# A change to a kernel

A Trainium2 kernel in raw Bass. Each change is traced through the code before it is run; then its result is given, and at the end why.

## The inputs

From the reference program:

~~~python
D_MODEL = 1024
BATCH = 1
SEQ = 256
DEPTH = 1
CHUNK = 64
Q_BLOCK = 128
SB_HEADS = 8
SB_HEAD_DIM = D_MODEL // SB_HEADS
SB_WIDTH = SB_HEADS * SB_HEAD_DIM
RET_HEADS = 4
RET_KEY_DIM = D_MODEL // RET_HEADS
RET_VAL_DIM = D_MODEL // RET_HEADS
RET_QK_WIDTH = RET_HEADS * RET_KEY_DIM
RET_WIDTH = RET_HEADS * RET_VAL_DIM
ROPE_BASE = 10000.0
EPS = 1e-6
SPLIT_SIZES = (SB_WIDTH, SB_WIDTH, SB_WIDTH, SB_WIDTH,
               RET_QK_WIDTH, RET_QK_WIDTH, RET_WIDTH, RET_WIDTH,
               D_MODEL, D_MODEL)
IN_COLS = sum(SPLIT_SIZES)
SPLIT_POINTS = tuple(int(v) for v in np.cumsum(SPLIT_SIZES)[:-1])
MLA_HEADS = 8
QK_NOPE = 64
QK_ROPE = 32
QK_HEAD = QK_NOPE + QK_ROPE
V_HEAD = 64
Q_LORA = 256
KV_LORA = 128
ROPE_THETA = 10000.0
RWKV_HEADS = 8
RWKV_HEAD = 64
RWKV_DIM = RWKV_HEADS * RWKV_HEAD
DECAY_LORA = 64
AAA_LORA = 64
GATE_LORA = 128
GN_EPS = 64e-5
PEER_HEADS = 8
N_KEYS = 128
N_EXPERTS = N_KEYS * N_KEYS
D_KEY = 256
HALF_KEY = D_KEY // 2
TOPK = 16
def setup_inputs(seed=0):
    out = dict(first_inputs(seed))
    for name, value in second_inputs(seed + 1).items():
        if name != "x":
            out[name + "_2"] = value
    return out
def setup_inputs(seed=0):
    import zlib
    import numpy as np
    out = dict(_drawn_inputs(seed))
    spreads = {}
    factors = {'b_merge': 8.0,
     'sb_q_gain': 8.0,
     'sb_k_gain': 8.0,
     'ret_out_gain': 3.529,
     'norm_mix_2': 5.083,
     'q_a_norm_2': 64.0,
     'w_uq_2': 17.644,
     'kv_a_norm_2': 64.0,
     'q_norm_2': 64.0,
     'k_norm_2': 64.0,
     'w_decay_up_2': 64.0,
     'w_aaa_up_2': 3.545,
     'aaa_base_2': 5.002,
     'k_k_2': 64.0,
     'k_a_2': 7.525,
     'r_k_2': 4.091,
     'ln_x_w_2': 64.0,
     'ln_x_b_2': 200.0,
     'norm_ffn_2': 39.168,
     'w_ukv_2': 5.022,
     'w_o_mla_2': 4.987,
     'decay_base_2': 8.0,
     'w_query_2': 8.0,
     'sub_keys1_2': 8.0,
     'sub_keys2_2': 8.0,
     'expert_down_2': 8.0,
     'expert_up_2': 8.0}
    for name, (base, spread) in spreads.items():
        noise = np.random.default_rng([zlib.crc32(name.encode()), seed]).standard_normal(out[name].shape)
        drawn = base * np.exp(spread * noise) if base else spread * noise
        out[name] = __import__('jax').numpy.asarray(drawn.astype(out[name].dtype))
    for name, factor in factors.items():
        out[name] = (out[name] * factor).astype(out[name].dtype)
    return out
~~~

## The kernel

This version passes the check below. Parts that the changes do not touch are left out, as marked.

~~~python
from contextlib import ExitStack
import numpy as np
import concourse.bass as bass
from concourse import mybir
from concourse.alu_op_type import AluOpType as ALU
F32 = mybir.dt.float32
I32 = mybir.dt.int32
U32 = mybir.dt.uint32
F32R = mybir.dt.float32r
ACT = mybir.ActivationFunctionType
AX = mybir.AxisListType.X
P = 128
S = 256
TT = S // P
D = 1024
KT = D // P
CW = 512
EPS = 1e-6
SB_H, SB_D = 8, 128
RET_H, RET_D, CHUNK = 4, 256, 64
MLA_H, NOPE, ROPE, VH, QH = 8, 64, 32, 64, 96
# ... lines 22 to 29 left out
Q_, K_, V_, G_, RQ, RK, RV, RG, M1, M2 = range(10)
# ... lines 31 to 71 left out
    at, where = 0, {}
# ... lines 73 to 78 left out
        self.used, self.at = [0] * 8, {}
    def use(self, key, b):
        assert key not in self.at, key
        self.at[key] = (b, self.used[b])
# ... lines 83 to 86 left out
        self.eng, self.sem, self.n = eng, sem, 0
    def settle(self, instruction):
        instruction.then_inc(self.sem, 1)
        self.n += 1
        self.eng.wait_ge(self.sem, self.n)
# ... lines 92 to 94 left out
def program(nc, ctx, I, out):
    pe, v, a, g, sp = nc.tensor, nc.vector, nc.scalar, nc.gpsimd, nc.sync
    def sem(name):
        return ctx.enter_context(nc.semaphore(name))
    psum = Banks()
    full = [sem(f"bank{b}_full") for b in range(8)]
    free = [sem(f"bank{b}_free") for b in range(8)]
    v_own, a_own, g_own = Own(v, sem("vector_own")), Own(a, sem("scalar_own")), Own(g, sem("pool_own"))
    tokens_in = [sem("tokens0_in"), sem("tokens1_in")]
    start_in, first_in, merge_in, mod_in = sem("start_in"), sem("first_in"), sem("merge_in"), sem("mod_in")
    second_in, third_in, peer_in = sem("second_in"), sem("third_in"), sem("peer_in")
    x_out, x_in, out_done = sem("x_out"), sem("x_in"), sem("out_done")
# ... lines 107 to 126 stand in the diff
    mod_out = [sem(f"mod_out{j}") for j in range(2)]
    sb_squared, sb_summed, sb_rooted, sb_gated = sem("sb_squared"), sem("sb_summed"), sem("sb_rooted"), sem("sb_gated")
# ... lines 129 to 156 left out
    cursor = [(nc.sbuf_base + 63) // 64 * 64]
    def carve(name, *shape, dt=F32):
        n = int(np.prod(shape)) * 4
        t = nc.alloc_sbuf_tensor_at(name, [P, *shape], dt, offset=cursor[0])
        cursor[0] += (n + 31) // 32 * 32
        assert cursor[0] <= nc.sbuf_usable_end, (name, cursor[0])
        return t.ap()
    bank = [ctx.enter_context(nc.psum_tensor(f"bank{b}", [P, CW], F32)).ap() for b in range(8)]
    def fill(key, b):
        b, n = psum.use(key, b)
        if n:
            pe.wait_ge(free[b], n)
        return bank[b]
    def filled(key):
        return full[psum.at[key][0]]
    def emptied(key):
        return free[psum.at[key][0]]
    def held(eng, key):
        b, n = psum.at[key]
        eng.wait_ge(full[b], n + 1)
        return bank[b]
    def clear(eng, key):
        b, n = psum.at[key]
        eng.wait_ge(free[b], n + 1)
    side_next, block_next = [0], [0]
# ... lines 182 to 184 left out
    ident = carve("ident", P)
    hT_at = cursor[0]
    hT = carve("hT", KT, S)
    hT_flat = hT.rearrange("p k n -> p (k n)")
    slot_at = cursor[0]
    slot = [carve(f"slot{j}", KT * CW) for j in range(2)]
    stat = carve("stat", 192)
# ... lines 192 to 198 stand in the diff
    zeros = carve("zeros", CW)
    persistent_top = cursor[0]
    def table(name):
        src, where = (I["first"], I["first_at"]) if name in I["first_at"] else (I["second"], I["second_at"])
        at, n = where[name]
        return src[:, at:at + n]
    w_in, w_in2, w_ada, mod_dram = I["w_in"][0], I["w_in_2"][0], I["w_ada_2"][0], I["mod_dram"]
# ... lines 206 to 216 left out
    def half_view(h):
        return slot[h // 2 % 2][:, h % 2 * (KT // 2) * CW:(h % 2 + 1) * (KT // 2) * CW].rearrange("p (k n) -> p k n", k=KT // 2)
# ... lines 219 to 231 left out
    P1 = carve("P1", TT, 10, D)
# ... lines 233 to 238 left out
    w_high_at = {h: h % 3 for h in range(40)}
    w_high_at.update({40 + n: (1, 2, 0, 3)[n % 4] for n in range(12)})
    w_low = []
# ... lines 242 to 255 stand in the diff
    ret_T = [carve(f"ret_T{j}", 2, 2, TT * P) for j in range(2)]
    ret_w = [carve(f"ret_w{j}", 3 * P) for j in range(2)]
    cursor[0] = work_top
# ... lines 259 to 265 stand in the diff
    cursor[0] = hT_at
    h_lo = carve("h_lo", KT, S)
# ... lines 268 to 273 left out
    cursor[0] = persistent_top
# ... lines 275 to 293 left out
    kpe = carve("kpe", TT, 1, ROPE)
    tmp = carve("tmp", TT, MLA_H * P)
# ... lines 296 to 307 stand in the diff
    Qv = Qm.rearrange("p t (h d) -> p t h d", h=MLA_H)
    KVv = KVm.rearrange("p t (h d) -> p t h d", h=MLA_H)
# ... lines 310 to 315 left out
    cursor[0] = block2_top
# ... lines 317 to 325 left out
    cursor[0] = mla_weights
    alpha, u0 = carve("alpha", TT, RD), carve("u0", TT, RD)
    cursor[0] = mu_at
# ... lines 329 to 337 left out
    cursor[0] = temps
    AT, BT, D1, D2, XI, YI, T1_ = (carve(n, TT, RH, RN) for n in ("AT", "BT", "D1", "D2", "XI", "YI", "T1_"))
    cursor[0] = temps
# ... lines 341 to 360 left out
    cursor[0] = slot_at + 4 * KT * CW
    up_low = [carve(f"up_low{j}", D) for j in range(4)]
    cursor[0] = hT_at
    hT_low = carve("hT_low", KT, S)
    cursor[0] = lasting_top
# ... lines 366 to 375 left out
    cursor[0] = gelu_at
    A_low = [carve(f"A_low{n}", S) for n in range(N_KEYS)]
    for j, at in enumerate((4 * 4 * D, 5 * 4 * D, 0, 4 * D)):
        cursor[0] = lasting_top + at
# ... lines 380 to 384 left out
    cursor[0] = gelu_at + 4 * KEPT * S
# ... lines 386 to 400 left out
    cursor[0] = gelu_at
# ... lines 402 to 417 left out
        block_next[0] = (b + 1) % 4
        sums = fill(key, b)[:, 0:w.shape[2]]
# ... lines 420 to 423 left out
    def pe_three(o, lhs, lhs_high, rhs, rhs_high, start, stop):
        pe.matmul(o, lhsT=lhs_high.bitcast(F32R), rhs=rhs_high.bitcast(F32R), start=start, stop=False,
                  skip_group_check=True)
        pe.matmul(o, lhsT=lhs_high.bitcast(F32R), rhs=rhs.bitcast(F32R), start=False, stop=False,
                  skip_group_check=True)
        return pe.matmul(o, lhsT=lhs.bitcast(F32R), rhs=rhs_high.bitcast(F32R), start=False, stop=stop,
                         skip_group_check=True)
# ... lines 431 to 444 stand in the diff
                             half == 0 and k == 0, half == 1 and k == KT // 2 - 1)
            if half:
                m.then_inc(filled(key), 1)
            elif t == 1:
                m.then_inc(half_done, 1)
    def pe_block(name, lhs, t, part=0, parts=1):
# ... lines 451 to 453 left out
        w = chunk_view(name)
# ... lines 455 to 466 stand in the diff
        for qk in range(2):
# ... lines 468 to 470 left out
    def pe_sb_score(i, j):
# ... lines 472 to 504 left out
    def pe_ret_weigh(i, j):
# ... lines 506 to 510 left out
        pe.matmul(o[:, RET_D:], lhsT=w[:, T1], rhs=x[1], start=False, stop=True).then_inc(filled(("reto", i, j)), 1)
    def pe_first_block():
        pe.wait_ge(start_in, 48)
        for t in range(TT):
            pe_features("h1", P1[:, :, Q_, :], 0, t)
# ... lines 516 to 522 stand in the diff
                    step(i, 0)
                    step(i, 1)
            for i in range(2):
                step = {2: pe_ret_turn, 3: pe_ret_score, 4: pe_ret_weigh}.get(x - RET[i])
                if step:
                    step(i, 0)
                    step(i, 1)
            if x == 39:
# ... lines 531 to 545 stand in the diff
                    clear(pe, ("oaT", 2 * t))
# ... lines 547 to 591 left out
    def pe_mla():
# ... lines 593 to 601 left out
        for t in range(TT):
# ... lines 603 to 609 stand in the diff
# ... lines 610 to 616 left out
        for i in range(2):
            for q, step in enumerate((None, pe_mla_turn, pe_mla_score, pe_mla_keys)):
# ... lines 619 to 624 stand in the diff
# ... lines 625 to 627 left out
    def pe_rwkv():
        for j, n in ((3, 256), (1, CW), (0, CW), (2, CW)):
            for t in range(TT):
                clear(pe, ("rw", j, 0, t))
                b = side(("shift", j, t))
                at = slice(MLA_IN + j * CW, MLA_IN + j * CW + n)
                m = pe.matmul(b[:, 0:n], lhsT=shift, rhs=P2[:, t, at], start=True, stop=(t == 0))
# ... lines 635 to 640 stand in the diff
            for w in range(2):
                pe.transpose(b[0:64, w * P:(w + 1) * P], x[:, 64 * w:64 * w + 64], ident)
            pe.transpose(b[:, 2 * P:3 * P], x[:, 2 * 64:], ident).then_inc(filled(("ldT", t)), 1)
# ... lines 644 to 896 left out
    def v_rstd(dst, sums, count):
        v.wait_ge(count[0], count[1])
        v_own.settle(v.reciprocal(dst, sums))
    def v_norm(tmp, base, t):
# ... lines 901 to 909 stand in the diff
                clear(v, key)
                v.tensor_tensor(to, to, over_tokens(bias, 4 * k, 4), ALU.add).then_inc(h_biased, 1)
# ... lines 912 to 943 stand in the diff
# ... lines 944 to 946 left out
            v_low(lo[at], b.rearrange("p (k n) -> p k n", k=4), hi[at]).then_inc(emptied((tag, k)), 1)
# ... lines 948 to 999 left out
    def v_project(c, t):
        if c < 16:
            v_take(("in", c, 0, t), P1c[:, t, c * CW:(c + 1) * CW])
# ... lines 1003 to 1009 stand in the diff
    def v_first_block():
        for k, x in enumerate((1.0, EPS, GN_EPS)):
            v.memset(col[:, k:k + 1], x).then_inc(constants_set, 1)
        v.memset(zeros, 0.0).then_inc(zeros_set, 1)
        for t in range(TT):
            v.wait_ge(tokens_in[t], 16)
# ... lines 1016 to 1029 stand in the diff
                    step(i, 0)
                    step(i, 1)
            for i in range(2):
# ... lines 1033 to 1037 left out
                step = {2: v_ret_turn, 3: v_ret_score}.get(q)
                if step:
                    step(i, 0)
                    step(i, 1)
# ... lines 1042 to 1055 stand in the diff
                v.wait_ge(ret_gated, 1)
# ... lines 1057 to 1063 left out
        at = slice(part * CW, (part + 1) * CW)
        key = name
# ... lines 1066 to 1079 left out
    def v_merge():
# ... lines 1081 to 1089 stand in the diff
        v.wait_ge(ret_squared, 1)
# ... lines 1091 to 1125 left out
        clear(v, ("out", 1, 0, 0))
# ... lines 1127 to 1138 stand in the diff
            v_rstd(r, r, (lat_rooted, j + 1))
# ... lines 1140 to 1195 left out
        for t, at in enumerate((slice(0, P), slice(P, 3 * P))):
# ... lines 1197 to 1208 left out
    def v_mla():
# ... lines 1210 to 1221 stand in the diff
        for half in range(2):
# ... lines 1223 to 1235 left out
        for dst, src, f, x, n, at in ((qh, Qv, 0, q_gain[:, 0:NOPE], NOPE, 0), (qh, Qv, 1, q_gain[:, NOPE:], ROPE, NOPE),
                                      (kh, KVv, 2, k_gain[:, 0:NOPE], NOPE, 0)):
# ... lines 1238 to 1248 left out
        v_take(("rw", 2, 0, 0), P2[:, 0, MLA_IN + 2 * CW:MLA_IN + 3 * CW])
# ... lines 1250 to 1260 stand in the diff
    def v_rwkv():
# ... lines 1262 to 1295 left out
        v.wait_ge(keys_decayed, 1)
# ... lines 1297 to 1302 stand in the diff
        for t in range(TT):
# ... lines 1304 to 1373 left out
    def v_mix():
# ... lines 1375 to 1391 left out
        for part in range(2):
# ... lines 1393 to 1398 stand in the diff
            v.tensor_tensor(aside2[:, 0, at], b, gt[:, at], ALU.mult).then_inc(emptied(("out2", c, 0, 0)), 1)
            clear(v, ("out2", c, 0, 0))
            v.tensor_tensor(X[:, 0, at], X[:, 0, at], aside2[:, 0, at], ALU.add).then_inc(x_half, 1)
        v_norm(peer_tmp, 4, 0)
# ... lines 1403 to 1416 stand in the diff
        v_high(hT_high, hT).then_inc(h_high_ready, 1)
# ... lines 1418 to 1432 left out
        sums = cand.rearrange("p o a b -> p o (a b)")
# ... lines 1434 to 1553 left out
    def a_load(dst, src, count):
        a.dma_start(dst, src, allow_slow_non_contiguous=True).then_inc(count, 16)
# ... lines 1556 to 1563 left out
    def a_root(dst, sums, n, eps_col, count):
        a.activation(dst, sums, ACT.Sqrt, bias=col[:, eps_col:eps_col + 1], scale=1.0 / n).then_inc(count, 1)
    def a_squares(tmp, base, t):
        a.activation(tmp[:, t, :], X[:, t, :], ACT.Square, accum_out=stat[:, t:t + 1]).then_inc(squared, 1)
        a.wait_ge(squared, base + t + 1)
# ... lines 1569 to 1578 stand in the diff
        for name, ap in (("cos", cos1), ("sin", sin1)):
# ... lines 1580 to 1587 left out
    def a_sb_squares():
# ... lines 1589 to 1591 left out
        for t in range(TT):
# ... lines 1593 to 1602 stand in the diff
            m = a.activation(sb_e[j], z[:, 0:3 * P], ACT.Abs)
# ... lines 1604 to 1607 left out
        for j in range(2):
            a.activation(sb_e[j], sb_e[j], ACT.Ln, bias=col[:, 0:1]).then_inc(sb_softplus, 1)
# ... lines 1610 to 1612 left out
    def a_ret_turn(i, j):
        b = held(a, ("retT", i, j, 1))
        a.copy(ret_T[j][:, 1, :, :], b.rearrange("p (h n) -> p h n", h=2)).then_inc(emptied(("retT", i, j, 1)), 1)
    def a_ret_weigh(i, j):
        o = held(a, ("reto", i, j))
        h = 2 * i + j
        a.copy(P1[:, :, RQ, h * RET_D:(h + 1) * RET_D], o.rearrange("p (t d) -> p t d", t=TT)
# ... lines 1620 to 1626 stand in the diff
    def a_turn_split(tag, hi):
        for k in range(4):
            b = held(a, (tag, k))
            at = (slice(None), slice(k % 2 * 4, k % 2 * 4 + 4), slice(k // 2 * P, (k // 2 + 1) * P))
            a.copy(hi[at].bitcast(F32R), b.rearrange("p (k n) -> p k n", k=4)).then_inc(turn_high, 1)
    def a_first_block():
        a.wait_ge(constants_set, 3)
        a.activation(cs[:, 0:1], col[:, 0:1], ACT.Sqrt)
# ... lines 1635 to 1650 stand in the diff
                a_take(("in", c, 0, 1), P1c[:, 1, c * CW:(c + 1) * CW])
            for i in range(4):
# ... lines 1653 to 1659 stand in the diff
                step = {2: a_ret_turn, 4: a_ret_weigh}.get(x - RET[i])
# ... lines 1661 to 1663 left out
            if x == 1:
# ... lines 1665 to 1673 stand in the diff
                        clear(a, ("in", c, 0, t))
                a.activation(P1[:, :, G_, :], P1[:, :, G_, :], ACT.Silu).then_inc(sb_gated, 1)
            if x == 33:
# ... lines 1677 to 1679 left out
                a.activation(P1[:, :, RG, :], P1[:, :, RG, :], ACT.Silu).then_inc(ret_gated, 1)
            if x == 28:
                a_merge_loads()
            if x == 36:
# ... lines 1684 to 1689 stand in the diff
        a_split(42)
        a_split(43)
        for t in range(TT):
            for c in range(16, 20):
                clear(a, ("in", c, 0, t))
            a.activation(P1[:, t, M1:M2 + 1, :], P1[:, t, M1:M2 + 1, :], ACT.Sigmoid).then_inc(merge_gated, 1)
# ... lines 1696 to 1717 left out
    def a_second_loads():
# ... lines 1719 to 1728 left out
        a_load(lora[0:64, 1, :], I["w_aaa_up_2"][0], second_in)
# ... lines 1730 to 1736 stand in the diff
        a_load(mu, I["mu_shift_2"][0].partition_broadcast(P), third_in)
# ... lines 1738 to 1752 left out
        for t, at in enumerate((slice(0, P), slice(P, 3 * P))):
# ... lines 1754 to 1829 left out
    def a_states():
# ... lines 1831 to 1838 left out
# ... lines 1839 to 1844 stand in the diff
        a_root(ys, ys, RN, 2, y_rooted)
# ... lines 1846 to 1924 left out
# ... lines 1925 to 1946 stand in the diff
        for j, n in ((3, 256), (1, CW), (0, CW), (2, CW)):
# ... lines 1948 to 1953 left out
            clear(g, ("upto", t))
# ... lines 1955 to 1960 stand in the diff
    def g_experts():
        g.wait_ge(zeroed, 16)
        for c in range(4):
            g.wait_ge(picks_ready, 3 * (c + 1))
            for h in range(PAIRS * c, PAIRS * (c + 1)):
                for t in range(TT):
# ... lines 1967 to 1969 left out
# ... lines 1970 to 1976 stand in the diff
        sp.dma_start(X[:, 0, :], I["x"][0, 0:P, :]).then_inc(tokens_in[0], 16)
        sp.dma_start(ident, table("ident")).then_inc(start_in, 16)
        sp.dma_start(X[:, 1, :], I["x"][0, P:, :]).then_inc(tokens_in[1], 16)
        sp.dma_start(gain1, I["norm_gain"][0].rearrange("(k p) -> p k", p=P),
# ... lines 1981 to 2019 stand in the diff
# ... lines 2020 to 2043 left out
    def s_experts():
# ... lines 2045 to 2052 left out
        for t in range(TT):
            sp.wait_ge(scattered[t][1], 16 * TOPK * PEER_H // 2)
# ... lines 2055 to 2058 left out
            s_up(p)
# ... lines 2060 to 2065 stand in the diff
                at = slice(half * CW, (half + 1) * CW)
                sp.wait_ge(scaled_ready, 2 * t + half + 1)
                sp.dma_start(out[0, t * P:(t + 1) * P, at], scaled[:, t, at]).then_inc(out_done, 16)
        sp.wait_ge(out_done, 16 * 4)
# ... lines 2070 to 2073 left out
def kernel(**inputs):
# ... lines 2075 to 2077 left out
    arrays, I = {}, {}
    def give(name, a):
        arrays[f"in_{name}_dram"] = a
        I[name] = nc.dram_tensor(f"in_{name}_dram", a.shape, mybir.dt.from_np(a.dtype), kind="ExternalInput").ap()
# ... lines 2082 to 2086 left out
    I["x_dram"] = nc.dram_tensor("x_dram", [S, D], F32, kind="Internal").ap()
    I["mod_dram"] = nc.dram_tensor("mod_dram", [1, 6 * D], F32, kind="Internal").ap()
# ... lines 2089 to 2091 left out
~~~

## The check

Each version is built for the chip and then run in the instruction-level simulator with its race detector on. The run must end, and the outputs must be finite and agree with the reference within bounds. A version can fail by a data race, a semaphore race, a deadlock, NaN or inf, wrong values, a read of memory that it has not written, or a refusal by the build. The simulator fills memory that was never written with NaN and refuses most reads of bytes that still belong to an earlier tile. The race detector takes semaphore waits and drains, with what follows from them, as order. Queue order serves between TensorE's matmuls and transposes, except in the row-tile case below; on another engine it does not order a compute instruction's write after an earlier compute instruction's read, whatever the distance. It also counts as data races, when nothing orders them, two engines on one PSUM bank and 32-partition quadrant, reads included; two matmuls from different row tiles of one tiling mode into one bank and quadrant; and two Pool instructions in which different Q7 cores both read or both write the same 16 partitions, the cores being counted from each operand's start partition. A wait on an engine's compute instruction covers its earlier compute instructions. Most reads of SBUF or PSUM bytes last written under another tensor's name are refused, padding included.

## Change 1, to the kernel above

~~~diff
--- before.py
+++ after.py
@@ -107,20 +107,20 @@
     chunk_in = [sem("slot0_in"), sem("slot1_in")]
     constants_set, silu_done = sem("constants_set"), sem("silu_done")
     squared, rooted, normed, h_biased = sem("squared"), sem("rooted"), sem("normed"), sem("h_biased")
-    AW = 256
-    SB, RET = [14 + 4 * i for i in range(4)], [30, 34]
-    ADA = (6, 18)
-    ada_at = {x: p for p, x in enumerate((1, 3, 5, 7, 11, 13))}
-    rows = [(5, 1, 0), (6, 0, 0), (8, 1, 1), (9, 0, 1), (12, 1, 2), (15, 1, 3), (16, 0, 2), (19, 1, 4), (21, 1, 5), (24, 1, 6),
-            (28, 1, 7), (30, 1, 8)]
-    row_at = {x: (n, who, m) for n, (x, who, m) in enumerate(rows)}
-    row_of = {(who, m): n for n, (x, who, m) in enumerate(rows)}
-    ada_load = {int((10.2 * (p - 1) + 8) / 6.7 + 3.99): p for p in range(2, ADA[1])}
-    ada_b_load = {rows[n - 2][0] + 6: n for n in range(2, len(rows))}
-    assert len(ada_load) == ADA[1] - 2 and len(ada_b_load) == len(rows) - 2
+    SB, RET = [12 + 5 * i for i in range(4)], [32, 35]
+    ada_at = {x: p for p, x in enumerate((1, 3, 5, 7, 11, 13, 14, 16, 18, 19, 21, 24, 26, 28, 29, 31))}
+    EARLY, PIECES = len(ada_at), 24
+    ada_x = list(ada_at)
+    row_at = {ada_x[2 * r + 1] + 1: r for r in range(EARLY // 2)}
+    row_x = list(row_at)
+    late_row = {(0, 0): 8, (0, 3): 9, (1, 1): 10}
+    mod_at = [g * D + h * CW for g in (0, 1, 3, 4, 2, 5) for h in range(2)]
+    ada_load = {ada_x[p] + 5: p + 2 for p in range(EARLY - 2)}
+    ada_b_load = {row_x[r] + 6: r + 2 for r in range(EARLY // 2 - 2)}
     SPLIT = 26
-    ada_in = [[sem(f"ada{who}{j}_in") for j in range(2)] for who in ("v", "g")]
-    ada_b_in, ada_summed = [sem(f"ada_b{j}_in") for j in range(2)], [sem("ada_summed_v"), sem("ada_summed_g")]
+    ada_in, ada_late_in = [sem(f"ada{j}_in") for j in range(2)], sem("ada_late_in")
+    ada_b_in, late_b_in, ada_summed = [sem(f"ada_b{j}_in") for j in range(2)], sem("late_b_in"), sem("ada_summed")
+    late_out, gt_in = sem("late_out"), sem("gt_in")
     half_in, half_done = [sem(f"half{j}_in") for j in range(4)], sem("half_done")
     w_high, w_low_made = sem("w_high"), sem("w_low_made")
     h_rounded, h_split, turn_high = sem("h_rounded"), sem("h_split"), sem("turn_high")
@@ -192,7 +192,7 @@
     col = carve("col", 3)
     cT, cs = carve("cT", KT), carve("cs", KT)
     gain1 = carve("gain1", KT)
-    modT = carve("modT", 8, KT)
+    modT = carve("modT", 6, KT)
     lasting_top = cursor[0]
     X = carve("X", TT, D)
     gt = carve("gt", D)
@@ -242,14 +242,14 @@
     h_hi = carve("h_hi", KT, S)
     w_hi = [carve(f"w_hi{j}", KT // 2, CW) for j in range(3)]
     work_top = cursor[0]
-    ada_w = [[P1[:, j, at:at + 2, :].rearrange("p g d -> p (g d)").rearrange("p (k n) -> p k n", k=KT) for j in range(2)]
-             for at in (RQ, M1)]
+    ada_w = [P1[:, j, M1:M2 + 1, :].rearrange("p g d -> p (g d)").rearrange("p (k n) -> p k n", n=CW) for j in range(2)]
+    ada_acc = [gt[:, j * CW:(j + 1) * CW] for j in range(2)]
+    h_raw = [P1[:, t, K_, :].rearrange("p (k n) -> p k n", k=KT) for t in range(TT)]
     sb_n = [carve(f"sb_n{j}", TT, 2, P) for j in range(2)]
     sb_T = [carve(f"sb_T{j}", 2, TT * P) for j in range(2)]
     sb_e = [carve(f"sb_e{j}", 3 * P) for j in range(2)]
     sb_p = [carve(f"sb_p{j}", 3 * P) for j in range(2)]
     sb_w = [carve(f"sb_w{j}", 3 * P) for j in range(2)]
-    ada_acc = [[carve(f"ada_acc{j}", 2 * AW) for j in range(2)], [gt[:, j * 2 * AW:(j + 1) * 2 * AW] for j in range(2)]]
     cursor[0] = work_top
     ret_t = [carve(f"ret_t{j}", TT, 2, P) for j in range(2)]
     ret_n = [carve(f"ret_n{j}", TT, 2, 2, P) for j in range(2)]
@@ -259,7 +259,7 @@
     oa_hi, oa_lo = carve("oa_hi", KT, S), carve("oa_lo", KT, S)
     w_hi.append(carve("w_hi3", KT // 2, CW))
     mod_rows = carve("mod_rows", P)
-    ada_b = [carve(f"ada_b{j}", 2 * AW) for j in range(2)]
+    ada_b = [carve(f"ada_b{j}", CW) for j in range(2)]
     for j in range(4):
         cursor[0] = slot_at + j * KT // 2 * CW * 4
         w_low.append(carve(f"w_low{j}", KT // 2, CW))
@@ -296,12 +296,15 @@
     Qm, KVm = carve("Qm", TT, MLA_H * QH), carve("KVm", TT, MLA_H * P)
     qh, kh = carve("qh", TT, MLA_H, QH), carve("kh", TT, MLA_H, QH)
     cs2 = carve("cs2", 4, TT * ROPE // 2)
-    ropet = [carve(f"ropet{j}", TT, MLA_H, ROPE // 2) for j in range(2)]
-    rope_c = carve("rope_c", TT, MLA_H, ROPE // 2)
     mla_i = [carve(f"mla_i{j}", TT, 2, QH) for j in range(4)]
     mla_T = [carve(f"mla_T{j}", 4, P) for j in range(4)]
     mla_s = [carve(f"mla_s{j}", 3 * P) for j in range(4)]
+    mla_w_at = cursor[0]
     mla_w = [carve(f"mla_w{j}", 3 * P) for j in range(4)]
+    ada_late, late_b = carve("ada_late", KT // 2, CW), ada_b[1]
+    cursor[0] = mla_w_at
+    ropet = [carve(f"ropet{j}", TT, MLA_H, ROPE // 2) for j in range(2)]
+    rope_c = carve("rope_c", TT, MLA_H, ROPE // 2)
     om = tmp[:, :, 0:MLA_H * VH]
     omT = hT_flat[:, 0:4 * S].rearrange("p (k n) -> p k n", k=4)
     st4 = stat[:, 112:144].rearrange("p (j n) -> p j n", j=4)
@@ -431,14 +434,14 @@
     def pe_halves(name, hi, lo, t, halves):
         i = chunk_at[name]
         key = (*name, 0, t)
-        if halves[0] == 0:
+        if key not in psum.at:
             b = block_next[0]
             block_next[0] = (b + 1) % 4
             fill(key, b)
         sums = bank[psum.at[key][0]]
         for half in halves:
             h = 2 * i + half
-            pe.wait_ge(w_low_made, h + 1)
+            pe.wait_ge(w_low_made, h)
             for k in range(KT // 2):
                 at = (slice(None), half * KT // 2 + k, slice(t * P, (t + 1) * P))
                 m = pe_three(sums, lo[at], hi[at], w_low[h % 4][:, k, :], w_hi[w_high_at[h]][:, k, :],
@@ -455,12 +458,26 @@
         n = w.shape[2] // parts
         pe_sums((*name, part, t), lhs, w[:, :, part * n:(part + 1) * n], t)
         chunk_end[name] = (*name, part, t)
-    def pe_ada_row(x):
-        if x in row_at:
-            n, who, m = row_at[x]
-            row = fill(("ada", n), 4 + n % 2)[0:1, :]
-            pe.wait_ge(ada_summed[who], 2 * m + 2)
-            pe.matmul(row, lhsT=col[:, 0:1], rhs=ada_acc[who][m % 2], start=True, stop=True).then_inc(filled(("ada", n)), 1)
+    def pe_first_half():
+        pe.wait_ge(half_in[0], 16)
+        for t in range(TT):
+            b = block_next[0]
+            block_next[0] = (b + 1) % 4
+            sums = fill(("in", 0, 0, t), b)
+            for k in (0, 1):
+                clear(pe, ("h1", t, k))
+            for k in range(KT // 2):
+                m = pe.matmul(sums, lhsT=h_raw[t][:, k, :], rhs=half_view(0)[:, k, :], start=(k == 0), stop=False,
+                              skip_group_check=True)
+        m.then_inc(half_done, 1)
+    def pe_ada_row(r, b):
+        row = fill(("ada", r), b)[0:1, :]
+        pe.wait_ge(ada_summed, 2 * r + 2)
+        pe.matmul(row, lhsT=col[:, 0:1], rhs=ada_acc[r % 2], start=True, stop=True).then_inc(filled(("ada", r)), 1)
+    def pe_late_row(r):
+        b = block_next[0]
+        block_next[0] = (b + 1) % 4
+        pe_ada_row(r, b)
     def pe_sb_turn(i, j):
         b = fill(("sbT", i, j), 4 + j)
         pe.wait_ge(sb_normed, 2 * i + j + 1)
@@ -516,7 +533,7 @@
         pe.wait_ge(constants_set, 3)
         for x in range(40):
             for i in range(4):
-                step = {1: pe_sb_turn, 2: pe_sb_score, 4: pe_sb_keep, 5: pe_sb_weigh}.get(x - SB[i])
+                step = {1: pe_sb_turn, 2: pe_sb_score, 5: pe_sb_keep, 6: pe_sb_weigh}.get(x - SB[i])
                 if step == pe_sb_turn and i == 0:
                     pe.wait_ge(first_in, 16 * 9)
                 if step:
@@ -531,15 +548,19 @@
                 for j in range(2):
                     clear(pe, ("sbo", 3, j))
                 pe_turn("oaT", tiles_of(P1[:, :, G_, :]))
-            if x < 2:
-                pe.wait_ge(h_split, 2 * x + 2)
-            for t in range(TT):
-                pe_halves(("in", x // 2), h_hi, h_lo, t, (x % 2,))
-            pe_ada_row(x)
+            if x == 0:
+                pe_first_half()
+            else:
+                for t in range(TT):
+                    if x == 1:
+                        pe.wait_ge(h_split, 2 * t + 2)
+                    pe_halves(("in", x // 2), h_hi, h_lo, t, (x % 2,))
+            if x in row_at:
+                pe_ada_row(row_at[x], 4 + row_at[x] % 2)
     def pe_merge():
         b = side(("modT",))
-        pe.wait_ge(mod_in, 48)
-        pe.transpose(b[:, 0:64], mod_rows[0:64, :], ident[0:64, 0:64]).then_inc(filled(("modT",)), 1)
+        pe.wait_ge(mod_in, 64)
+        pe.transpose(b[:, 0:48], mod_rows[0:48, :], ident[0:48, 0:48]).then_inc(filled(("modT",)), 1)
         for c in range(2):
             for t in range(TT):
                 if c == 0:
@@ -603,7 +624,7 @@
             pe_block(("rw", 1), hT, t)
         for k in range(2):
             clear(pe, ("latT", k))
-        pe.wait_ge(second_in, 16 * 25)
+        pe.wait_ge(second_in, 16 * 24)
         n = MLA_H * QH // 2
         for half in range(2):
             for t in range(TT):
@@ -619,6 +640,8 @@
                 if step:
                     for j in range(4):
                         step(i, j)
+                if (i, q) in late_row:
+                    pe_late_row(late_row[i, q])
                 pe_block(("gate", 2 * i + q // 2), hT, q % 2)
             for j in range(4):
                 pe_mla_weigh(i, j)
@@ -635,6 +658,7 @@
                 if t == 1:
                     m = pe.matmul(b[:, 0:n], lhsT=carry, rhs=P2[:, 0, at], start=False, stop=True)
                 m.then_inc(filled(("shift", j, t)), 1)
+        pe_late_row(11)
         pe.wait_ge(lora_in, 1)
         for t in range(TT):
             b, x = side(("ldT", t)), RW[:, t, 3 * RD:]
@@ -901,9 +925,11 @@
         r = stat[:, 2 + t:3 + t]
         v_rstd(r, r, (rooted, base + t + 1))
         v.tensor_scalar(tmp[:, t, :], X[:, t, :], r, None, ALU.mult).then_inc(normed, 1)
-    def v_features(tag, gain, bias, t):
+    def v_features(tag, gain, bias, t, raw=None):
         for k in range(2):
             key, to = (tag, t, k), hT[:, 4 * k:4 * k + 4, t * P:(t + 1) * P]
+            if raw is not None:
+                to = raw[:, 4 * k:4 * k + 4, :]
             b = held(v, key).rearrange("p (k n) -> p k n", k=4)
             v.tensor_tensor(to, b, over_tokens(gain, 4 * k, 4), ALU.mult).then_inc(emptied(key), 1)
             if bias is not None:
@@ -912,32 +938,43 @@
     def v_take(key, dst):
         b = held(v, key)
         v.tensor_copy(dst, b[:, 0:dst.shape[1]]).then_inc(emptied(key), 1)
-    def v_ada_sum(x):
-        if x in ada_at:
-            p = ada_at[x]
-            m = p // 2
-            acc, w = ada_acc[0][m % 2][:, p % 2 * AW:(p % 2 + 1) * AW], ada_w[0][p % 2]
-            v.wait_ge(ada_in[0][p % 2], 16 * (m + 1))
-            if m > 1:
-                held(v, ("ada", row_of[0, m - 2]))
-            v_own.settle(v.tensor_scalar(acc, w[:, 0, :], cs[:, 0:1], None, ALU.mult))
-            for k in range(1, KT):
-                i = v.scalar_tensor_tensor(acc, w[:, k, :], cs[:, k:k + 1], acc, ALU.mult, ALU.add)
-                if k < KT - 1:
-                    v_own.settle(i)
-            i.then_inc(ada_summed[0], 1)
-    def v_ada_row(x):
-        if x in row_at:
-            n, who, m = row_at[x]
-            b = held(v, ("ada", n))
-            v.wait_ge(ada_b_in[n % 2], 16 * (n // 2 + 1))
-            v.tensor_tensor(ada_b[n % 2][0:1, :], b[0:1, :], ada_b[n % 2][0:1, :], ALU.add).then_inc(emptied(("ada", n)), 1)
+    def v_ada_sum(p):
+        r = p // 2
+        if p < EARLY:
+            w = ada_w[p % 2]
+            v.wait_ge(ada_in[p % 2], 16 * (r + 1))
+        else:
+            w = ada_late
+            v.wait_ge(ada_late_in, 16 * (p - EARLY + 1))
+        acc = ada_acc[r % 2]
+        if p % 2:
+            v.wait_ge(ada_summed, p)
+        elif r > 1:
+            held(v, ("ada", r - 2))
+        for k in range(KT // 2):
+            c = cs[:, KT // 2 * (p % 2) + k:KT // 2 * (p % 2) + k + 1]
+            if p % 2 == 0 and k == 0:
+                m = v.tensor_scalar(acc, w[:, k, :], c, None, ALU.mult)
+            else:
+                m = v.scalar_tensor_tensor(acc, w[:, k, :], c, acc, ALU.mult, ALU.add)
+            if k < KT // 2 - 1:
+                v_own.settle(m)
+        m.then_inc(ada_summed, 1)
+    def v_ada_row(r):
+        b = held(v, ("ada", r))
+        if r < EARLY // 2:
+            to = ada_b[r % 2]
+            v.wait_ge(ada_b_in[r % 2], 16 * (r // 2 + 1))
+        else:
+            to = late_b
+            v.wait_ge(late_b_in, 16 * (r - EARLY // 2 + 1))
+        v.tensor_tensor(to[0:1, :], b[0:1, :], to[0:1, :], ALU.add).then_inc(emptied(("ada", r)), 1)
     def v_high(dst, src):
         return v.tensor_copy(dst.bitcast(F32R), src)
     def v_low(dst, src, high):
         return v.tensor_tensor(dst.bitcast(F32R), src, high, ALU.subtract)
     def v_split(h):
-        v.wait_ge(w_high, h + 1)
+        v.wait_ge(w_high, h)
         v_low(w_low[h % 4], half_view(h), w_hi[w_high_at[h]]).then_inc(w_low_made, 1)
     def v_turn_split(tag, hi, lo, n, banks=range(4)):
         for k in banks:
@@ -1003,7 +1040,6 @@
         else:
             if c == 16 and t == 0:
                 v.wait_ge(merge_in, 32)
-                v.wait_ge(ada_summed[1], ADA[1])
             b = held(v, ("in", c, 0, t))
             m = v.tensor_tensor(P1c[:, t, c * CW:(c + 1) * CW], b, bmerge[:, (c - 16) // 2, c % 2 * CW:(c % 2 + 1) * CW], ALU.add)
             m.then_inc(emptied(("in", c, 0, t)), 1)
@@ -1016,14 +1052,19 @@
             v_norm(P1[:, :, Q_, :], 0, t)
         v.wait_ge(start_in, 48)
         for t in range(TT):
-            v_features("h1", gain1, None, t)
-        v_split(0)
+            v_features("h1", gain1, None, t, h_raw[t])
+        for t in range(TT):
+            for k in range(2):
+                v.wait_ge(h_rounded, 2 * t + k + 1)
+                at = (slice(None), slice(4 * k, 4 * k + 4), slice(t * P, (t + 1) * P))
+                v_low(h_lo[at], h_raw[t][:, 4 * k:4 * k + 4, :], h_hi[at]).then_inc(h_split, 1)
         v_split(1)
         for x in range(40):
-            v_ada_row(x - 1)
+            if x - 1 in row_at:
+                v_ada_row(row_at[x - 1])
             for i in range(4):
                 q = x - SB[i]
-                step = {0: v_sb_norm, 1: v_sb_turn, 3: v_sb_score, 4: v_sb_keep, 5: v_sb_weigh}.get(q)
+                step = {0: v_sb_norm, 1: v_sb_turn, 3: v_sb_score, 5: v_sb_keep, 6: v_sb_weigh}.get(q)
                 if step == v_sb_weigh and i == 0:
                     v.wait_ge(sb_gated, 1)
                 if step:
@@ -1042,14 +1083,15 @@
             v_split(x + 2)
             if x == 0:
                 v.wait_ge(silu_done, 1)
-            v_ada_sum(x)
+            if x in ada_at:
+                v_ada_sum(ada_at[x])
             if x % 2 == 0 and x:
                 c = x // 2 - 1
                 for t in range(TT if c > 15 else 1):
                     v_project(c, t)
             if x in (9, 10):
                 v_sb_sums(x - 9)
-            if x == 13:
+            if x == 11:
                 v_sb_roots()
             if x == 37:
                 v.wait_ge(merge_in, 32)
@@ -1081,9 +1123,9 @@
         v_split(42)
         v_split(43)
         b = held(v, ("modT",))
-        v.tensor_copy(modT.rearrange("p a k -> p (a k)"), b[:, 0:64]).then_inc(emptied(("modT",)), 1)
+        v.tensor_copy(modT.rearrange("p a k -> p (a k)"), b[:, 0:48]).then_inc(emptied(("modT",)), 1)
         clear(v, ("modT",))
-        for k, x in ((1, 6), (4, 7)):
+        for k, x in ((1, 4), (3, 5)):
             m = v.scalar_tensor_tensor(modT[:, x, :], modT[:, k, :], 1.0, modT[:, x, :], ALU.add, ALU.mult)
         m.then_inc(mod_ready, 1)
         v.wait_ge(mod_ready, 1)
@@ -1127,12 +1169,12 @@
         v_norm(P2[:, :, 0:D], 2, 0)
         clear(v, ("out", 0, 0, 1))
         v.tensor_tensor(X[:, 1, 0:CW], X[:, 1, 0:CW], aside1[:, 1, 0:CW], ALU.add).then_inc(x_added, 1)
-        v_features("h2", modT[:, 6, :], modT[:, 0, :], 0)
+        v_features("h2", modT[:, 4, :], modT[:, 0, :], 0)
         clear(v, ("out", 1, 0, 1))
         v.tensor_tensor(X[:, 1, CW:], X[:, 1, CW:], aside1[:, 1, CW:], ALU.add).then_inc(x_added, 1)
         v.wait_ge(x_added, 2)
     def v_lat():
-        v.wait_ge(second_in, 16 * 25)
+        v.wait_ge(second_in, 16 * 24)
         clear(v, ("mla", 0, 1))
         for j, n in enumerate((Q_LORA, KV_LORA, ROPE)):
             r = stat[:, 48 + 2 * j:50 + 2 * j]
@@ -1210,12 +1252,14 @@
         v_norm(P2[:, :, 0:D], 2, 1)
         clear(v, ("h2", 0, 1))
         v_take(("mla", 0, 0), P2[:, 0, 0:MLA_IN])
-        v_features("h2", modT[:, 6, :], modT[:, 0, :], 1)
+        v_features("h2", modT[:, 4, :], modT[:, 0, :], 1)
         v_lat()
         v_angles()
         v_take(("rw", 0, 0, 0), P2[:, 0, MLA_IN:MLA_IN + CW])
+        v_ada_sum(16)
         v_turn("latT", by_tile(latT, 3), 2, 3)
         v_take(("rw", 1, 0, 0), P2[:, 0, MLA_IN + CW:MLA_IN + 2 * CW])
+        v_ada_sum(17)
         n = MLA_H * QH // 2
         for half in range(2):
             v_take(("uq", half, 0), Qm[:, 0, half * n:(half + 1) * n])
@@ -1250,11 +1294,19 @@
         v_take(("rw", 3, 0, 0), P2[:, 0, MLA_IN + 3 * CW:MLA_IN + 3 * CW + 256])
         for i in range(2):
             for q, step in enumerate((v_mla_stage, v_mla_turn, v_mla_score, v_mla_keys)):
+                if q == 2:
+                    v_ada_sum(19 + 3 * i)
                 for j in range(4):
                     step(i, j)
+                if q == 0:
+                    if i == 0:
+                        v_ada_row(8)
+                    v_ada_sum(18 + 3 * i)
                 if q % 2 == 0:
                     c = 2 * i + q // 2
                     v_take(("gate", c, 0, 0), P2[:, 0, GATES + c * CW:GATES + (c + 1) * CW])
+            v_ada_row(9 + i)
+            v_ada_sum(20 + 3 * i)
             for j in range(4):
                 v_mla_weigh(i, j)
         v_turn("omT", by_tile(omT, 4), 2)
@@ -1297,6 +1349,7 @@
         v.tensor_tensor(beta, beta, a_, ALU.mult).then_inc(chains_ready, 1)
         for tag, dst in (("alphaT", arT[:, :, 0, :]), ("rhoT", arT[:, :, 1, :]), ("kappaT", kappaT), ("betaT", betaT)):
             v_turn(tag, by_tile(dst, 4), 2)
+        v_ada_row(11)
         v.wait_ge(bonus_raw, 1)
         v.tensor_reduce(bonus_h, by_head(y), AX, ALU.add).then_inc(bonus_ready, 1)
         clear(v, ("betaT", 1))
@@ -1393,6 +1446,7 @@
             for t in range(TT):
                 v_gated(("o_rwkv", part, t), part, t, lambda t, at: gate2(1, t, at), aside2, merged2, aside2, None)
         v_turn("m2T", by_tile(hT, KT), 4)
+        v.wait_ge(gt_in, 16)
         for c in range(2):
             at = slice(c * CW, (c + 1) * CW)
             b = held(v, ("out2", c, 0, 0))
@@ -1403,14 +1457,14 @@
         for c in range(2):
             at = slice(c * CW, (c + 1) * CW)
             if c:
-                v_features("h3", modT[:, 7, :], modT[:, 3, :], 0)
+                v_features("h3", modT[:, 5, :], modT[:, 2, :], 0)
             clear(v, ("out2", c, 0, 1))
             v_own.settle(v.tensor_tensor(aside2[:, 1, at], aside2[:, 1, at], gt[:, at], ALU.mult))
             v.tensor_tensor(X[:, 1, at], X[:, 1, at], aside2[:, 1, at], ALU.add).then_inc(x_added, 1)
         v.wait_ge(x_added, 4)
     def v_query():
         v_norm(peer_tmp, 4, 1)
-        v_features("h3", modT[:, 7, :], modT[:, 3, :], 1)
+        v_features("h3", modT[:, 5, :], modT[:, 2, :], 1)
         b = held(v, ("keysT",))
         v.tensor_copy(keysT, b[:, 0:2 * P].rearrange("p (k n) -> p k n", k=2)).then_inc(emptied(("keysT",)), 1)
         v.wait_ge(h_biased, 8)
@@ -1569,10 +1623,9 @@
         a_root(stat[:, 2 + t:3 + t], stat[:, t:t + 1], D, 1, rooted)
     def a_ada_store(x):
         if x in row_at:
-            n, who, m = row_at[x]
-            at = 2 * AW * (3 * who + m)
-            clear(a, ("ada", n))
-            a.dma_start(mod_dram[:, at:at + 2 * AW], ada_b[n % 2][0:1, :]).then_inc(mod_out[n % 2], 16)
+            r = row_at[x]
+            clear(a, ("ada", r))
+            a.dma_start(mod_dram[:, mod_at[r]:mod_at[r] + CW], ada_b[r % 2][0:1, :]).then_inc(mod_out[r % 2], 16)
     def a_first_loads():
         for name, ap in (("negtri", negtri), ("negones", negones), ("lt", lt), ("ltbias", ltbias)):
             a_load(ap, table(name), first_in)
@@ -1593,10 +1646,11 @@
             a.activation(sb_sq[:, t], P1[:, t, Q_:K_ + 1, :], ACT.Square).then_inc(sb_squared, 1)
     def a_mod_loads():
         for j in range(2):
-            a.wait_ge(mod_out[j], 16 * len(rows) // 2)
-        a_load(mod_rows[0:48, :], mod_dram.rearrange("a (r p) -> (a r) p", p=P), mod_in)
-        a_load(mod_rows[48:56, :], I["norm_mix_2"][0].rearrange("(r p) -> r p", p=P), mod_in)
-        a_load(mod_rows[56:64, :], I["norm_ffn_2"][0].rearrange("(r p) -> r p", p=P), mod_in)
+            a.wait_ge(mod_out[j], 16 * EARLY // 4)
+        for n, (at, g) in enumerate(((0, 0), (16, 3))):
+            a_load(mod_rows[at:at + 16, :], mod_dram[0, g * D:(g + 2) * D].rearrange("(r p) -> r p", p=P), mod_in)
+        a_load(mod_rows[32:40, :], I["norm_mix_2"][0].rearrange("(r p) -> r p", p=P), mod_in)
+        a_load(mod_rows[40:48, :], I["norm_ffn_2"][0].rearrange("(r p) -> r p", p=P), mod_in)
     def a_sb_score(i):
         for j in range(2):
             z = held(a, ("sbz", i, j))
@@ -1620,7 +1674,7 @@
                ).then_inc(emptied(("reto", i, j)), 1)
     def a_split(h):
         a.wait_ge(half_in[h % 4], 16 * (h // 4 + 1))
-        used = [g for g in range(h) if w_high_at[g] == w_high_at[h]]
+        used = [g for g in range(1, h) if w_high_at[g] == w_high_at[h]]
         if used:
             half_used(a, used[-1])
         a.copy(w_hi[w_high_at[h]].bitcast(F32R), half_view(h)).then_inc(w_high, 1)
@@ -1635,16 +1689,18 @@
         for t in range(TT):
             a.wait_ge(tokens_in[t], 16)
             a_squares(P1[:, :, Q_, :], 0, t)
-        a_split(0)
         for t in range(TT):
             for k in range(2):
                 clear(a, ("h1", t, k))
                 at = (slice(None), slice(4 * k, 4 * k + 4), slice(t * P, (t + 1) * P))
-                a.copy(h_hi[at].bitcast(F32R), hT[at]).then_inc(h_rounded, 1)
+                a.copy(h_hi[at].bitcast(F32R), h_raw[t][:, 4 * k:4 * k + 4, :]).then_inc(h_rounded, 1)
         a_split(1)
         a.wait_ge(start_in, 48)
         a.activation(cs, cT, ACT.Silu).then_inc(silu_done, 1)
         for x in range(40):
+            if x == 11:
+                a.wait_ge(sb_summed, 1)
+                a_root(stat[:, 0:32], stat[:, 0:32], SB_D, 1, sb_rooted)
             a_split(x + 2)
             if x % 2 == 0 and 0 < x <= 32:
                 c = x // 2 - 1
@@ -1653,7 +1709,7 @@
                 q = x - SB[i]
                 if q == 2:
                     a_sb_score(i)
-                if q == 4:
+                if q == 5:
                     a_sb_keep(i, 0)
                     a_sb_keep(i, 1)
             for i in range(2):
@@ -1665,9 +1721,6 @@
                 a_first_loads()
             if x == 8:
                 a_sb_squares()
-            if x == 11:
-                a.wait_ge(sb_summed, 1)
-                a_root(stat[:, 0:32], stat[:, 0:32], SB_D, 1, sb_rooted)
             if x == 17:
                 for c in range(4, 8):
                     for t in range(TT):
@@ -1684,6 +1737,8 @@
                 a_mod_loads()
             if x == 39:
                 a_turn_split("oaT", oa_hi)
+                for j in range(2):
+                    clear(a, ("reto", 1, j))
                 a.activation(ret_sq, ret_o, ACT.Square).then_inc(ret_squared, 1)
             a_ada_store(x - 2)
     def a_merge():
@@ -1730,7 +1785,6 @@
         a_load(w_gate, I["w_gate_up_2"][0], second_in)
         a_load(lora[64:65, 0, :], I["decay_base_2"], second_in)
         a_load(lora[64:65, 1, :], I["aaa_base_2"], second_in)
-        a_load(gt, mod_dram[0, 2 * D:3 * D].partition_broadcast(P), second_in)
         for name in ("k_k_2", "k_a_2", "ln_x_w_2", "ln_x_b_2"):
             a_load(vec[name], I[name][0].partition_broadcast(P), third_in)
         a_load(vec["r_k_2"], I["r_k_2"][0].rearrange("h d -> (h d)").partition_broadcast(P), third_in)
@@ -1839,6 +1893,8 @@
         for t in range(TT):
             a_take(("yd", t), y[:, t, :])
     def a_mix():
+        a.wait_ge(late_out, 16 * 4)
+        a_load(gt, mod_dram[0, 2 * D:3 * D].partition_broadcast(P), gt_in)
         a.wait_ge(y_centred, 1)
         a.activation(ysq, y, ACT.Square).then_inc(y_squared, 1)
         a.wait_ge(y_summed, 1)
@@ -1925,22 +1981,31 @@
     a_mix()
     a_query()
     a_experts()
-    def g_first_block():
-        for n, (t, k) in enumerate(((0, 0), (1, 0), (0, 1), (1, 1))):
-            at = (slice(None), slice(4 * k, 4 * k + 4), slice(t * P, (t + 1) * P))
-            g.wait_ge(h_rounded, 2 * t + k + 1)
-            g.tensor_tensor(h_lo[at].bitcast(F32R), hT[at], h_hi[at], ALU.subtract).then_inc(h_split, 1)
-        g.wait_ge(silu_done, 1)
-        for p in range(ADA[1]):
-            m = p // 2
-            acc, w = ada_acc[1][m % 2][:, p % 2 * AW:(p % 2 + 1) * AW], ada_w[1][p % 2]
-            g.wait_ge(ada_in[1][p % 2], 16 * (m + 1))
-            g_own.settle(g.tensor_tensor(w, w, cs.unsqueeze(2).broadcast_to([P, KT, AW]), ALU.mult))
-            for k in (4, 2):
-                g_own.settle(g.tensor_tensor(w[:, 0:k, :], w[:, 0:k, :], w[:, k:2 * k, :], ALU.add))
-            if m > 1:
-                held(g, ("ada", row_of[1, m - 2]))
-            g.tensor_tensor(acc, w[:, 0, :], w[:, 1, :], ALU.add).then_inc(ada_summed[1], 1)
+    def g_late_piece(p):
+        r, k = p // 2, p % 2 * D // 2
+        if p > EARLY:
+            g.wait_ge(ada_summed, p)
+        g.dma_start(ada_late, w_ada[k:k + D // 2, mod_at[r]:mod_at[r] + CW].rearrange("(k p) n -> p k n", p=P)
+                    ).then_inc(ada_late_in, 16)
+    def g_late_bias(r):
+        if r > EARLY // 2:
+            g.wait_ge(late_out, 16 * (r - EARLY // 2))
+        g.dma_start(late_b[0:1, :], I["b_ada_2"][:, mod_at[r]:mod_at[r] + CW]).then_inc(late_b_in, 16)
+    def g_late_store(r):
+        clear(g, ("ada", r))
+        g.dma_start(mod_dram[:, mod_at[r]:mod_at[r] + CW], late_b[0:1, :]).then_inc(late_out, 16)
+    def g_late():
+        held(g, ("out", 1, 0, 1))
+        for j in range(2):
+            g.wait_ge(mod_out[j], 16 * EARLY // 4)
+        g_late_bias(8)
+        g_late_piece(16)
+        for r in range(8, 12):
+            g_late_piece(2 * r + 1)
+            if r < 11:
+                g_late_piece(2 * r + 2)
+                g_late_store(r)
+                g_late_bias(r + 1)
     def g_rwkv():
         g.wait_ge(x_added, 2)
         g.wait_ge(third_in, 16 * 6)
@@ -1955,6 +2020,7 @@
         g.tensor_tensor(kappa, kx, beta, ALU.mult).then_inc(keys_decayed, 1)
         g_own.settle(g.tensor_tensor(y, r_, kx, ALU.mult))
         g.tensor_tensor(y, y, both(vec["r_k_2"]), ALU.mult).then_inc(bonus_raw, 1)
+        g_late_store(11)
         g.wait_ge(y_centred, 1)
         g.wait_ge(bonus_ready, 1)
         g.tensor_tensor(by_head(v_), by_head(v_), each(bonus_h), ALU.mult).then_inc(bonus_v, 1)
@@ -1970,7 +2036,7 @@
                     for k in range(TOPK):
                         g.indirect_dma_start(C_dram, bass.IndirectOffsetOnAxis(ap=places[:, x, k:k + 1], axis=0),
                                              gates[:, x, k:k + 1], None, compute_op=ALU.add).then_inc(scattered[t][h % 2], 16)
-    g_first_block()
+    g_late()
     g_rwkv()
     g_experts()
     def s_start():
@@ -1981,39 +2047,30 @@
                      allow_slow_non_contiguous=True).then_inc(start_in, 16)
         sp.dma_start(cT, I["c_2"][0].rearrange("(k p) -> p k", p=P),
                      allow_slow_non_contiguous=True).then_inc(start_in, 16)
-    def s_ada(who, p):
-        at = AW * (ADA[0] * who + p)
+    def s_ada(p):
+        r, k = p // 2, p % 2 * D // 2
         if p > 1:
-            sp.wait_ge(ada_summed[who], p - 1)
-        sp.dma_start(ada_w[who][p % 2], w_ada[:, at:at + AW].rearrange("(k p) n -> p k n", p=P)).then_inc(ada_in[who][p % 2], 16)
-    def s_ada_b(n):
-        x, who, m = rows[n]
-        at = 2 * AW * (3 * who + m)
-        if n > 1:
-            sp.wait_ge(mod_out[n % 2], 16 * (n // 2))
-        sp.dma_start(ada_b[n % 2][0:1, :], I["b_ada_2"][:, at:at + 2 * AW]).then_inc(ada_b_in[n % 2], 16)
+            sp.wait_ge(ada_summed, p - 1)
+        sp.dma_start(ada_w[p % 2], w_ada[k:k + D // 2, mod_at[r]:mod_at[r] + CW].rearrange("(k p) n -> p k n", p=P)
+                     ).then_inc(ada_in[p % 2], 16)
+    def s_ada_b(r):
+        if r > 1:
+            sp.wait_ge(mod_out[r % 2], 16 * (r // 2))
+        sp.dma_start(ada_b[r % 2][0:1, :], I["b_ada_2"][:, mod_at[r]:mod_at[r] + CW]).then_inc(ada_b_in[r % 2], 16)
     def s_halves():
         for h in range(2 * SPLIT):
-            if h in ada_load:
-                s_ada(1, ada_load[h])
-            if h - 4 in ada_at and ada_at[h - 4] + 2 < ADA[0]:
-                s_ada(0, ada_at[h - 4] + 2)
-            if h in ada_b_load:
-                s_ada_b(ada_b_load[h])
             if h > 3:
                 half_used(sp, h - 4)
             name, w, c0, n = chunks[h // 2]
             rows = slice(h % 2 * D // 2, (h % 2 + 1) * D // 2)
             sp.dma_start(half_view(h), w[rows, c0:c0 + n].rearrange("(k p) n -> p k n", p=P)).then_inc(half_in[h % 4], 16)
-            if h == 1:
-                s_ada(1, 0)
-            if h == 2:
-                s_ada(0, 0)
-                s_ada(1, 1)
-            if h == 3:
-                s_ada(0, 1)
-                s_ada_b(0)
-                s_ada_b(1)
+            if h in (2, 3):
+                s_ada(h - 2)
+                s_ada_b(h - 2)
+            if h in ada_load:
+                s_ada(ada_load[h])
+            if h in ada_b_load:
+                s_ada_b(ada_b_load[h])
     def s_chunks():
         for i, (name, w, c0, n) in enumerate(chunks):
             if i < SPLIT:
@@ -2060,6 +2117,7 @@
         sp.wait_ge(x_out, 16)
         sp.wait_ge(tile_done, N_KEYS // 2)
         sp.dma_start(X_back, I["x_dram"].rearrange("(t p) d -> p t d", p=P)).then_inc(x_in, 16)
+        sp.wait_ge(late_out, 16 * 4)
         sp.dma_start(gt_back, mod_dram[0, 5 * D:6 * D].partition_broadcast(P)).then_inc(x_in, 16)
         for t in range(TT):
             for half in range(2):
~~~

### Trace

1. Hunks in order.
 - Schedule constants: `SB`, `RET`, `ada_at`, `row_at`, `late_row`, `mod_at`, load maps; semaphores `ada_late_in`, `late_b_in`, `late_out`, `gt_in`.
 - `modT` 8 to 6 rows; `ada_w` becomes P1's M1..M2, `ada_acc` becomes the halves of `gt`, `h_raw` is P1's K_ rows.
 - `ropet`, `rope_c` overlay `mla_w`; `ada_late` is new; `late_b` is `ada_b[1]`.
 - PE: half 0 as plain fp32 matmuls, the first-block schedule, `pe_ada_row`, `pe_late_row`.
 - Vector: `raw` features, `h_lo`, all modulation sums, row adds, new modT indices.
 - Scalar: no `a_split(0)`, earlier root, four mod loads, `gt` load moved to `a_mix`.
 - Pool: `g_late` replaces its sums. SP: new load order, a wait before `gt_back`.

2. Half 0. `pe_first_half` reads `h_raw[t]` after `clear(pe, ("h1", t, k))`; that increment hangs on the Vector multiply that writes `h_raw`. `half_in[0] >= 16` covers the weight half. k=0 has `start`, and half 1 finds `key` in `psum.at` and continues with no start until k=3 stops. `m.then_inc(half_done, 1)` occurs once, after t=1, as before. Counts: the first `w_high` and `w_low_made` now belong to h=1, so waits for `h` are exact; h=3 has no earlier user of `w_hi[0]`, matching `range(1, h)`. Closed.

3. Is `h_raw` overwritten early? Chunk 2 lands in K_ at x=6. Its fill follows PE's `h_split >= 4`, which follows Vector's `h_rounded` waits, so all three readers are finished. Vector's own read-after-write on `h_raw` goes through `h_rounded`, behind Scalar's `clear`. Closed.

4. Early pieces. w holds k=4 by 512. p=0 starts acc with `cs[:,0]`; p=1 waits `ada_summed >= 1` and uses `cs[:,4..7]`, matching rows 512.. of `w_ada`. p=4 (r=2) holds `("ada", 0)` before reusing `ada_acc[0]`; p=15 runs at x=31. Rows run at x = 4, 8, 14, 17, 20, 25, 29, 32, and Vector drains each at the next x.
 SP: p=2 at h=6 waits 1, p=15 at h=33 waits 14 (piece 13, x=28). The half it may delay is 34, needed by the split at x=32. No cycle. Biases: r=7 at h=31 needs `mod_out[1] >= 48`, row 5 being stored at x=27, before half 31 is even split. Closed.

5. Vector reads `ada_w` and later writes M1 there with no queue protection, and the wait on `ada_summed[1]` is gone. Is the write ordered? Chunk 16 is written at x=34. At x=33 `held(v, ("ada", 7))` follows PE's wait `ada_summed >= 16`, so every read has completed. Closed by that wait.

6. SB: keep and weigh move by one step and spacing grows from 4 to 5, so weigh(i) still meets turn(i+1) and keep(i) meets norm(i+1). Heads 0: sums at x=9, 10, root and roots at x=11, norm at 12. At x=11 Scalar roots before its split 13; Vector's split 13 precedes `v_sb_roots`; the root needs only x=10. `sb_gated` comes at Scalar x=17, used at x=18. RET[0]=32 sits relative to SB[3]=27 as 30 did to 26.

7. RET spacing drops to 3: score(0) at 35, weigh(0) 36, turn(1) 37, score(1) 38, weigh(1) 39. `ret_n` rewritten near 35 follows the turn held at 34. Scalar's `ret_T` write at 37 follows its `held` of reto(0). `ret_w` at 38 follows retT(1), behind weigh(0) on PE. Does Square read `ret_o` before the copies at the same x finish? The added `clear(a, ("reto", 1, j))` orders it. `oa_hi` lies over the ret tiles but is written after oaT, which PE issues after weigh(1). `w_hi3`, at work_top+16 KiB over `ret_w`, is written by split 43, after Scalar held reto(1). Closed.

8. Modulation columns. `mod_at` puts rows 0..7 on groups 0, 1, 3, 4. Two 16-row loads plus two gains make 48 rows and `mod_in` 64. modT: 0 and 1 for mix, 2 and 3 for ffn, 4 and 5 the gains; pairs (1,4), (3,5) and the h2, h3 calls agree. `16 * EARLY // 4` is 64, four rows per j.

9. Late pieces. `g_late` waits for the out matmul and both `mod_out`, so `ada_b[1]` is free. Piece p waits `ada_summed >= p`, meaning p pieces consumed: one buffer is safe, and `ada_late_in` never has two DMAs in flight.
 Walk: Vector 16, 17; PE row 8 waits 18; Vector row 8, 18; Pool store 8, bias 9, piece 19; Vector 19 at q=2; PE row 9 waits 20 at q=3; row 9, 20; then 21 at i=1 q=0; PE row 10 waits 22 at q=1; Vector 22 at q=2; row 10, 23. Each `store` waits only for a row add already reached, each `bias` for a store. Piece 22 needs no row 10 drain. Closed.

10. Block banks. Row 10 holds one bank from q=1 while gate 2 t1, gate 3 t0, gate 3 t1 take the other three; Vector drains row 10 right after the loop without needing a further block fill. Row 11 is issued before the ldT transposes but drained only after Vector's alphaT..betaT turns. Would four block fills lie between, making PE wait on Vector? ldT uses `side`; the remaining PE lines there are left out, so this stays unresolved and is not a finding.

11. `gt`. The old load is removed and `second_in` falls to 24 in both printed waits. Scalar now loads `gt` after `late_out >= 64`; that includes row 11's store, which follows PE's read of the last acc. Vector waits `gt_in`. Group 5 is likewise awaited by SP before `gt_back`. Pool reaches store 11 after `bonus_raw`, and Vector drains row 11 before waiting on it. Closed.

12. Space. `ropet` and `rope_c` take 3 KiB of `mla_w`'s 6 KiB; `ada_late` adds 8 KiB, a net 5 KiB. Whether it meets `ada_b[1]`, `aside1` or a later RWKV tile depends on carves that are left out; the total cannot be formed. The rope scratch is used before the staging that leads to `mla_w`. The row matmul's operands are fp32 with 512 columns, one bank, as the Trainium skill's PSUM page requires. Pool's new instructions are DMAs and waits that touch only SBUF and DRAM.

13. Weighing. No printed line yields a certain fault. The riskiest new accesses are the overwrite of `ada_w` by chunk 16, closed by `held(v, ("ada", 7))`, and the overwrite of `gt`, closed by `a.wait_ge(late_out, 16 * 4)`. Residual doubt is the placement of `ada_late` and `late_b` and the block bank of row 11. The forecast is a pass.

Verdict before the run: it passes the check (chance of passing: 70 in 100).

### Result

The version passed the check. It also gave the right result on a Trainium2 chip.

## Why change 1 passed

A near version deadlocked:

~~~text
DeadlockException: Deadlock detected!
simulate(): machine quiescent with 52 timeline(s) still parked — deadlock:
  core 0 I-11485: parked on SemWait { wait: SyncWait { sync_type: semaphore, id: 101, ant_name: Some("bank1_full"), wait_mode: sem_ge_imm, wait_value: Some(20), wait_reg: None }, receive_overhead_ns: 11 }
  core 0 I-14705: parked on SemWait { wait: SyncWait { sync_type: semaphore, id: 102, ant_name: Some("bank2_full"), wait_mode: sem_ge_imm, wait_value: Some(20), wait_reg: None }, receive_overhead_ns: 8 }
[cut]
~~~

From that version to this one:

~~~diff
--- before.py
+++ after.py
@@ -1300,11 +1300,11 @@
                     step(i, j)
                 if q == 0:
-                    v_ada_row(8 + 2 * i)
+                    if i == 0:
+                        v_ada_row(8)
                     v_ada_sum(18 + 3 * i)
                 if q % 2 == 0:
                     c = 2 * i + q // 2
                     v_take(("gate", c, 0, 0), P2[:, 0, GATES + c * CW:GATES + (c + 1) * CW])
-            if i == 0:
-                v_ada_row(9)
+            v_ada_row(9 + i)
             v_ada_sum(20 + 3 * i)
             for j in range(4):
~~~

The easiest place to break is the order of late row adds and piece sums on Vector. PE's row 10 waits `pe.wait_ge(ada_summed, 2 * r + 2)`, that is 22, so pieces 20 and 21 must both be summed. PE issues it at `(1, 1): 10`. The version that passes sums piece 21 at i=1, q=0 (`18 + 3 * i`) and drains the row only after the q loop, with `v_ada_row(9 + i)`.

The near version called `v_ada_row(8 + 2 * i)` before `v_ada_sum(18 + 3 * i)`. At i=1 Vector therefore entered `held(v, ("ada", 10))` with 21 pieces summed (0 to 20), while PE needed the 22nd, which stood next in Vector's own stream. Neither could advance.

The message shows waits on `bank1_full` and `bank2_full` for 20. Late rows sit in the block banks, so one of them is likely Vector's hold on row 10; the message names neither engine nor row. At i=0 the same line was harmless, since row 8 needs 18 and pieces 16 and 17 were summed before the loop. The rule comes from the code: a consumer must not wait for a row before its own stream has made the row's inputs.

The trace in hindsight. Step 9 decided it: its walk sums 21, lets PE row 10 wait for 22, and drains row 10 after 22, which is the order the near version broke.

Step 6 is false in one place: RET[0]=32 "sits relative to SB[3]=27 as 30 did to 26". The offsets are 5 and 4; what matches is that each lies one before the last weigh, 33 and 31. The conclusion is unaffected.

Step 10 left row 11's block bank open and step 12 left the placement of `ada_late` and `late_b` open, both on left-out lines; step 12's order of rope scratch before staging also rested on them. The pass settles all three for the simulator, and the chip run gave the right result.

To carry over. When partial sums and the draining of their matmul row are interleaved in one engine's stream, check for every loop trip that all pieces the matmul's wait counts stand before the drain in that stream.
